# A change to a kernel

A Trainium2 kernel in Tile. Each change is traced through the code before it is run; then its result is given, and at the end why.

## The inputs

From the reference program:

~~~python
D_MODEL = 1024
BATCH = 1
SEQ = 1024
DEPTH = 1
CHUNK = 64
LEFT_CHUNKS = 8
BAND = (LEFT_CHUNKS + 1) * CHUNK
ATT_HEADS = 8
ATT_HEAD_DIM = 64
ATT_WIDTH = ATT_HEADS * ATT_HEAD_DIM
MAX_REL = 128
LRU_WIDTH = D_MODEL
LRU_BLOCKS = 16
LRU_BLOCK = LRU_WIDTH // LRU_BLOCKS
CONV_WIDTH = 4
LRU_C = 8.0
D_FF = 2816
N_SUB = 3
EPS = 1e-6
PROJ_SIZES = (ATT_WIDTH, ATT_WIDTH, ATT_WIDTH, LRU_WIDTH, LRU_WIDTH, D_MODEL, D_MODEL)
PROJ_WIDTH = sum(PROJ_SIZES)
kernel_name = "hybrid_chunked_attn_rglru_macaron_block"
_drawn_inputs = setup_inputs
def setup_inputs(seed: int = 0) -> dict:
    key = jax.random.key(seed)
    ks = jax.random.split(key, 24)
    L, D, F, W = DEPTH, D_MODEL, D_FF, LRU_WIDTH
    nrm = lambda k, shape, fan_in: jax.random.normal(k, shape, jnp.float32) * (fan_in ** -0.5)
    u = jax.random.uniform(ks[20], (L, W), jnp.float32, 0.9, 0.999)
    p = u ** (1.0 / LRU_C)
    lam = jnp.log(p) - jnp.log1p(-p)
    return {
        "x": jax.random.normal(ks[0], (BATCH, SEQ, D), jnp.float32),
        "c": jax.random.normal(ks[1], (BATCH, D), jnp.float32),
        "w_ada": nrm(ks[2], (L, D, N_SUB * 3 * D), D) * 0.5,
        "b_ada": 0.02 * jax.random.normal(ks[3], (L, N_SUB * 3 * D), jnp.float32),
        "norm_pre": 1.0 + 0.05 * jax.random.normal(ks[4], (L, N_SUB, D), jnp.float32),
        "norm_post": 1.0 + 0.05 * jax.random.normal(ks[5], (L, N_SUB, D), jnp.float32),
        "ffn1_w_gu": nrm(ks[6], (L, D, 2 * F), D),
        "ffn1_w_down": nrm(ks[7], (L, F, D), F),
        "w_in": nrm(ks[8], (L, D, PROJ_WIDTH), D),
        "rel_bias": 0.5 * jax.random.normal(ks[9], (L, ATT_HEADS, 2 * MAX_REL + 1), jnp.float32),
        "conv_w": nrm(ks[10], (L, CONV_WIDTH, W), CONV_WIDTH),
        "conv_b": 0.02 * jax.random.normal(ks[11], (L, W), jnp.float32),
        "lru_wa": nrm(ks[12], (L, LRU_BLOCKS, LRU_BLOCK, LRU_BLOCK), LRU_BLOCK),
        "lru_ba": 0.02 * jax.random.normal(ks[13], (L, W), jnp.float32),
        "lru_wx": nrm(ks[14], (L, LRU_BLOCKS, LRU_BLOCK, LRU_BLOCK), LRU_BLOCK),
        "lru_bx": 0.02 * jax.random.normal(ks[15], (L, W), jnp.float32),
        "lru_lambda": lam,
        "w_att_o": nrm(ks[16], (L, ATT_WIDTH, D), ATT_WIDTH),
        "w_rec_o": nrm(ks[17], (L, W, D), W),
        "w_out": nrm(ks[18], (L, D, D), D),
        "ffn2_w_gu": nrm(ks[19], (L, D, 2 * F), D),
        "ffn2_w_down": nrm(ks[21], (L, F, D), F),
    }
def setup_inputs(seed=0):
    import zlib
    import numpy as np
    out = dict(_drawn_inputs(seed))
    spreads = {}
    factors = {'norm_post': 3.156, 'rel_bias': 3.193, 'conv_b': 3.043, 'lru_ba': 26.935, 'lru_bx': 8.0}
    for name, (base, spread) in spreads.items():
        noise = np.random.default_rng([zlib.crc32(name.encode()), seed]).standard_normal(out[name].shape)
        drawn = base * np.exp(spread * noise) if base else spread * noise
        out[name] = __import__('jax').numpy.asarray(drawn.astype(out[name].dtype))
    for name, factor in factors.items():
        out[name] = (out[name] * factor).astype(out[name].dtype)
    return out
~~~

## The kernel

This version passes the check below. Parts that the changes do not touch are left out, as marked.

~~~python
from contextlib import ExitStack
from functools import partial
from types import SimpleNamespace
import concourse.bass as bass
import concourse.tile as tile
from concourse import mybir
from concourse.masks import make_identity
from concourse._compat import with_exitstack
F32 = mybir.dt.float32
F32R = mybir.dt.float32r
BF16 = mybir.dt.bfloat16
AF = mybir.ActivationFunctionType
ALU = mybir.AluOpType
PE_ENGINE = mybir.EngineType.PE
CORE_ENGINES = {PE_ENGINE, mybir.EngineType.DVE, mybir.EngineType.Activation, mybir.EngineType.Pool}
ALL_ENGINES = {
    mybir.EngineType.PE, mybir.EngineType.DVE, mybir.EngineType.Activation, mybir.EngineType.Pool, mybir.EngineType.SP
}
PSUM = bass.MemoryType.PSUM
DRAM = bass.MemoryType.DRAM
P = 128
S = 1024
D = 1024
KB = D // P
SB = S // P
DFF = 2816
NF = DFF // P
HEADS = 8
HD = 64
AW = 512
EPS = 1e-6
# ... lines 32 to 44 stand in the diff
def kernel_body(
    ctx: ExitStack,
    tc: tile.TileContext,
    x, c, w_ada, b_ada, norm_pre, norm_post, ffn1_w_gu, ffn1_w_down, w_in, rel_rows,
    conv_w, conv_b, lru_wa, lru_ba, lru_wx, lru_bx, lru_lambda, w_att_o, w_rec_o,
    w_out, ffn2_w_gu, ffn2_w_down, out,
    upto: int = 3,
):
    nc = tc.nc
    x = x[0]
    out = out[0]
    w_ada = w_ada[0]
    w_in = w_in[0]
    cpool = ctx.enter_context(tc.tile_pool(name="cpool", bufs=1))
    hpool = ctx.enter_context(tc.tile_pool(name="hpool", bufs=16))
    wpool = ctx.enter_context(tc.tile_pool(name="wpool", bufs=4))
    pool = ctx.enter_context(tc.tile_pool(name="pool", bufs=1))
    dpool = ctx.enter_context(tc.tile_pool(name="dpool", bufs=1, space=DRAM))
    cnt = [0]
    tmp = [None]
    def nm(s):
        cnt[0] += 1
        return f"{s}_{cnt[0]}"
    def t4(name, dtype=F32, shape=(P, 1024)):
        return pool.tile(list(shape), dtype, tag="t4", bufs=22, name=nm(name))
    def tu(name, dtype=F32, shape=(P, 1024)):
        return tmp[0].tile(list(shape), dtype, tag="u", bufs=3, name=nm(name))
    def tv(name, shape=(P, 512)):
        return tmp[0].tile(list(shape), F32, tag="v", bufs=2, name=nm(name))
    def small(name, n=1):
        return cpool.tile([P, n], F32, tag=f"small{n}", bufs=12 if n == 1 else 2, name=nm(name))
    ident = cpool.tile([P, P], F32, name="ident")
    make_identity(nc, ident)
    ones_r = cpool.tile([P, P], F32R, name="ones_r")
    nc.vector.tensor_scalar(ones_r, ident, 0.0, 1.0, op0=ALU.mult, op1=ALU.add)
    ones = ones_r.bitcast(F32)
    nhalf = cpool.tile([P, 1], F32, name="nhalf")
    nc.vector.memset(nhalf, -0.5)
    ps = [None]
    nbank = [6]
    def bank(name):
        return ps[0].tile([P, 512], F32, tag="ps", bufs=nbank[0], name=nm(name))
    tr_home = ["tr"]
    def trbank(name):
        if tr_home[0] == "ps":
            return bank(name)
        return ps[0].tile([P, 512], F32, tag="tr", bufs=2, name=nm(name))
    colsA = cpool.tile([P, 104], F32, name="colsA")
    colsB = cpool.tile([P, 64], F32, name="colsB")
    def load_columns():
        rowsC = tu("rowsC", shape=(P, P))
        nc.sync.dma_start(rowsC[0:8, :], c.rearrange("o (k p) -> (o k) p", p=P))
        rowsA = tu("rowsA", shape=(P, P))
        nc.sync.dma_start(rowsA[0:72, :], b_ada.rearrange("o (k p) -> (o k) p", p=P))
        nc.sync.dma_start(rowsA[72:96, :], norm_pre.rearrange("o s (k p) -> (o s k) p", p=P))
        pa = trbank("pa")
        nc.tensor.transpose(pa[:, 0:8], rowsC[0:8, :], ident[0:8, 0:8])
        nc.scalar.activation(c_act, pa[:, 0:8], AF.Silu)
        nc.tensor.transpose(pa[:, 8:104], rowsA[0:96, :], ident[0:96, 0:96])
        nc.vector.tensor_copy(colsA[:, 8:104], pa[:, 8:104])
        nc.vector.tensor_scalar(colsA[:, 16:24], colsA[:, 16:24], 1.0, None, op0=ALU.add)
    def load_columns_b():
        rowsB = tu("rowsB", shape=(P, P))
        nc.scalar.dma_start(rowsB[0:32, :], conv_w.rearrange("o j (k p) -> (o j k) p", p=P))
        for i, v in enumerate((conv_b, lru_ba, lru_bx, lru_lambda)):
            nc.scalar.dma_start(rowsB[32 + 8 * i : 40 + 8 * i, :], v.rearrange("o (k p) -> (o k) p", p=P))
        yield
        yield
        yield
        pb = trbank("pb")
        nc.tensor.transpose(pb[:, 0:64], rowsB[0:64, :], ident[0:64, 0:64])
        nc.vector.tensor_copy(colsB, pb[:, 0:64])
        yield
    def split(raw, hi, lo, eng=None):
        nc.scalar.copy(hi, raw)
        (eng or nc.vector).tensor_tensor(lo, raw, hi.bitcast(F32), op=ALU.subtract)
    def prep(src, shape, eng=None, spare=False):
        raw = wpool.tile(shape, F32, tag="raw", bufs=3, name=nm("raw"))
        nc.sync.dma_start(raw, src)
        if spare:
            hi, lo = t4("wh", F32R, shape), t4("wl", F32R, shape)
        else:
            hi = wpool.tile(shape, F32R, tag="wh", bufs=4, name=nm("wh"))
            lo = wpool.tile(shape, F32R, tag="wl", bufs=4, name=nm("wl"))
# ... lines 129 to 152 left out
    BANK = "needs a bank"
    def ada_acc(v, alloc):
        acc = alloc("acc")
        for k in range(KB):
            if raw_home[0] == "t4":
                raw = t4("rawa")
            elif raw_home[0] == "u":
                raw = tu("rawa")
            else:
                raw = wpool.tile([P, 1024], F32, tag="raw", bufs=3, name=nm("rawa"))
# ... lines 163 to 172 left out
    def ada_cols(v):
        acc = None
        for acc in ada_acc(v, tu):
# ... lines 176 to 194 left out
    def ada_load(j):
        raws = []
        for half in range(2):
            raw = t4("rawa", shape=(P, 4, 2, P))
# ... lines 199 to 231 left out
    def ada_gate(sub, res_w, alloc=tu):
# ... lines 233 to 239 left out
        bb = tu("bb")
        nc.sync.dma_start(bb, brow(b_ada[0, v * D : (v + 1) * D]))
        for h in range(2):
            sl = slice(h * 512, (h + 1) * 512)
            ah, al = (tmp[0].tile([P, 512], F32R, tag="junk", bufs=2, name=nm("acch")) for _ in range(2))
# ... lines 245 to 250 left out
        bb2 = tu("bb2")
# ... lines 252 to 257 left out
    at = [None]
    def bg(n=1, banks=True):
        for _ in range(n):
            while bgq and (banks or at[0] is not BANK):
                try:
                    at[0] = next(bgq[0])
# ... lines 264 to 277 left out
    def new_h():
        hh = [hpool.tile([P, S], F32R, tag="h", bufs=16, name=nm("hh")) for _ in range(KB)]
        hl = [hpool.tile([P, S], F32R, tag="h", bufs=16, name=nm("hl")) for _ in range(KB)]
# ... lines 281 to 284 left out
    def evac_h(sub, sh, k, pt, hh, hl, on_act, with_lo=True, eng=None):
# ... lines 286 to 288 left out
        h32 = tv("h32")
# ... lines 290 to 302 left out
    class Epilogue:
# ... lines 304 to 307 left out
        def fetch(self, sb, alloc=tu):
# ... lines 309 to 342 left out
        def drain(self, n, **kw):
            for _ in range(min(n, len(self.ready))):
                half, k = self.ready.pop(0)
                self.make(half, [self.y[half * 4 + i] for i in range(4)], (k,), **kw)
        def finish(self, head, wait=HEAD_WAIT):
            for i, _ in enumerate(head):
                if i >= wait or (self.ready and self.ready[0][0] == 0):
                    self.drain(1)
                if i == 0:
                    self.update(SB - 3)
                    self.update(SB - 2)
                    self.norm(SB - 3)
                if i == 2:
                    self.update(SB - 1)
                    self.norm(SB - 2)
                if i == 5:
                    self.norm(SB - 1)
            self.drain(KB)
        def push_last(self, sb, y, pd):
# ... lines 362 to 366 left out
            junk = [tmp[0].tile([P, D], BF16, tag="junk", bufs=2, name=nm("junk")) for _ in range(2)]
# ... lines 368 to 380 left out
    def mm3(dst, w, kk, xhk, xlk, sh, first, last):
        sl = slice(sh * 512, (sh + 1) * 512)
        wh, wl = w
        nc.tensor.matmul(dst, wh[:, kk, :], xhk[:, sl], start=first, stop=False)
        nc.tensor.matmul(dst, wh[:, kk, :], xlk[:, sl], start=False, stop=False)
        nc.tensor.matmul(dst, wl[:, kk, :], xhk[:, sl], start=False, stop=last)
    def proj(w, xh, xl, shs=(0, 1), n=KB):
        dst = [bank("pj") for _ in shs]
# ... lines 389 to 392 left out
    ORDER = (1, 2, 6, 5, 7, 3, 4)
    def ffn(sub, w_gu, w_down, hh, hl, xin, xout):
# ... lines 395 to 398 left out
        direct = DIRECT[sub]
# ... lines 400 to 403 left out
        def gate_mul(fb, sh, pg, pu, alloc):
            a32 = alloc("a32", shape=(P, 512))
# ... lines 406 to 408 left out
        def load(fb, i):
            if fb >= NF or (fb, i) in wts or (fb, i) in raws:
                return
            spare = fb == 2 and sub == 0
            shape = [P, KB, P]
            if spare or fb > direct and i == 1:
                raw = t4("sr", F32, shape)
            elif fb == 1 and sub == 0:
                raw = tu("sr", F32, shape)
            else:
                raw = wpool.tile(shape, F32, tag="raw", bufs=3, name=nm("raw"))
            c0 = i * DFF + fb * P
            nc.sync.dma_start(raw, w_gu[:, c0 : c0 + P].rearrange("(k p) n -> p k n", p=P))
            raws[fb, i] = raw, spare
        def cut(fb, i):
            if (fb, i) not in raws:
                return
            raw, spare = raws.pop((fb, i))
            shape = [P, KB, P]
            if spare:
                hi, lo = t4("sh", F32R, shape), t4("sl", F32R, shape)
            else:
                hi = wpool.tile(shape, F32R, tag="wh", bufs=4, name=nm("wh"))
                lo = wpool.tile(shape, F32R, tag="wl", bufs=4, name=nm("wl"))
            split(raw, hi, lo, nc.gpsimd if fb < direct and sub == 0 or fb == 1 else nc.vector)
            wts[fb, i] = hi, lo
        def part(fb, sh, k):
            for i in range(2):
                if k == 0:
                    acc[fb, sh, i] = bank("pj")
                mm3(acc[fb, sh, i], wts[fb, i], k, hh[k], hl[k], sh, k == 0, k == KB - 1)
        def finish(fb, sh, alloc=None):
            gate_mul(fb, sh, acc.pop((fb, sh, 0)), acc.pop((fb, sh, 1)), alloc or tv)
        def fetch_raw():
            for i in range(2):
                load(0, i)
            load(1, 0)
        def fetch(n):
            for fb in range(n):
                for i in range(2):
                    load(fb, i)
                    cut(fb, i)
        hs, dif = {}, {}
        def sums():
            recon = {}
            def whole(kk):
                if kk < 4:
                    recon[kk] = top, bot = t4("top"), t4("bot")
                    for dst, k in ((top, kk), (bot, kk + 4)):
                        nc.gpsimd.tensor_tensor(dst, hh[k].bitcast(F32), hl[k].bitcast(F32), op=ALU.add)
            whole(0)
            yield
            for kk in range(4):
                top, bot = recon.pop(kk)
                w_, x_, y_, z_ = top[:, h1], top[:, h2], bot[:, h1], bot[:, h2]
                def high(i, s32):
                    hs[i, kk] = t4("hs", F32R, (P, 2, 512))
                    nc.scalar.copy(hs[i, kk][:, 0], s32)
                def low(i, s32):
                    t = hs[i, kk]
                    nc.vector.tensor_tensor(t[:, 1], s32, t[:, 0].bitcast(F32), op=ALU.subtract)
                s1, s2 = tv("hsum"), tv("hsum")
                nc.vector.tensor_tensor(s1, x_, w_, op=ALU.subtract)
                high(5, s1)
                whole(kk + 1)
                nc.vector.tensor_tensor(s2, z_, s1, op=ALU.subtract)
                high(6, s2)
                yield
                low(5, s1)
                nc.vector.tensor_tensor(y_, y_, s2, op=ALU.subtract)
                high(4, y_)
                yield
                low(6, s2)
                nc.vector.tensor_tensor(z_, z_, x_, op=ALU.subtract)
                yield
                low(4, y_)
                dif[kk] = z_
                yield
        def differences(kk):
            nc.scalar.copy(hh[kk][:, h2], dif[kk])
            nc.vector.tensor_tensor(hl[kk][:, h2], dif[kk], hh[kk][:, h2].bitcast(F32), op=ALU.subtract)
        summing = sums()
        def sum_step(n=1):
            for _ in range(n):
                next(summing, None)
        def moving(i, kk):
            if i in (4, 5, 6):
                t = hs[i, kk]
                return t[:, 0], t[:, 1]
            k, sl = {1: (kk, h1), 2: (kk + 4, h1), 3: (kk + 4, h2), 7: (kk, h2)}[i]
            return hh[k][:, sl], hl[k][:, sl]
        mixed, first_sum = {}, {}
        first_of = [None]
        def mix(fb, i):
            if fb >= NF:
                return
            g, u = raws[fb, 0][0], raws[fb, 1][0]
            a, b, c, e = g[:, :4], g[:, 4:], u[:, :4], u[:, 4:]
            def pool(out, p, q, op):
                nc.gpsimd.tensor_tensor(out, p, q, op=op)
            if i == 1:
                s1 = first_sum[fb] = tv("wsum", shape=(P, 4, P))
                pool(s1, c, e, ALU.add)
                pool(c, a, c, ALU.subtract)
            s1 = first_sum[fb]
            src = {1: a, 2: b, 6: a, 5: s1, 7: c, 3: b, 4: e}[i]
            if i == 6:
                pool(a, s1, a, ALU.subtract)
            tag = ("wh", "wl")[ORDER.index(i) % 2]
            t = wpool.tile([P, 2, 4, P], F32R, tag=tag, bufs=4, name=nm("wm"))
            nc.scalar.copy(t[:, 0], src)
            nc.vector.tensor_tensor(t[:, 1], src, t[:, 0].bitcast(F32), op=ALU.subtract)
            if i == 6:
                pool(b, b, a, ALU.subtract)
            mixed[fb, i] = t
        def product(fb, i, dst, first, last):
            t = mixed.pop((fb, i))
            for kk in range(4):
                xh, xl = moving(i, kk)
                nc.tensor.matmul(dst, t[:, 0, kk, :], xh, start=first and kk == 0, stop=False, skip_group_check=True)
                nc.tensor.matmul(dst, t[:, 0, kk, :], xl, start=False, stop=False, skip_group_check=True)
                nc.tensor.matmul(dst, t[:, 1, kk, :], xh, start=False, stop=last and kk == 3, skip_group_check=True)
        def block(fb, after):
            act, uv, pp = t4("act"), t4("mixes"), tu("pp", shape=(P, 512))
            low, upp, u, v = act[:, h1], act[:, h2], uv[:, h1], uv[:, h2]
            chain, b2 = bank("psX"), bank("psY")
            def vec(out, p, q, op=ALU.add):
                nc.vector.tensor_tensor(out, p, q, op=op)
            def run(i, dst, first):
                product(fb, i, dst, first, True)
            run(1, chain, True)
            nc.scalar.copy(u, chain)
            after(1)
            run(2, b2, True)
            vec(u, b2, u)
            nc.scalar.activation(low, u, AF.Silu)
            after(2)
            run(6, chain, False)
            nc.scalar.copy(v, chain)
            after(6)
            b3 = bank("psZ")
            run(5, b3, True)
            nc.scalar.copy(pp, b3)
            after(5)
            run(7, chain, False)
            vec(pp, chain, pp)
            after(7)
            run(3, b3, False)
            vec(v, b3, v)
            nc.scalar.activation(upp, v, AF.Silu)
            vec(upp, upp, pp, ALU.mult)
            after(3)
            run(4, chain, False)
            vec(low, low, chain, ALU.mult)
            after(4)
            nc.sync.dma_start(act_d[fb * P : (fb + 1) * P, :], act)
            if fb % 2 == 0:
                first_of[0] = act
            elif fb - 1 >= direct:
                kept[fb - 1, fb] = first_of[0], act
        def head():
            for fb in range(2):
                for k in range(KB):
# ... lines 572 to 613 stand in the diff
            load(direct + 1, 1)
            for fb in range(direct, NF):
                def after(i):
                    mix(fb + 1, i)
                    next(jobs, None)
                    if i == 3:
                        if next(early, BANK) is BANK and sub == 0:
                            raw_home[0] = "u"
                            bg(1)
                            raw_home[0] = "raw"
                    if fb == NF - 1 and i in ORDER[4:]:
                        units.fetch(ORDER[4:].index(i) + 1)
                ready[0] = fb
                block(fb, after)
                for i in range(2):
                    raws.pop((fb + 1, i), None)
                    load(fb + 2, i)
            ready[0] = NF
        PAIRS = NF // 2
        STREAM = (1, 2, 6, 5, 7, 3, 4)
        act_of = {1: (act_d, 0, 0), 2: (act_d, 1, 0), 4: (act_d, 1, 1), 6: (act_s, 0, 0),
                  7: (act_s, 0, 1), 3: (act_s, 1, 0), 5: (act_s, 1, 1)}
        down_of = {1: (w_down, 0, 0), 2: (w_down, 1, 0), 3: (w_down, 1, 1), 5: (down_s, 0, 0),
                   7: (down_s, 0, 1), 4: (down_s, 1, 0), 6: (down_s, 1, 1)}
        ready = [0]
        def rows(t, fb):
            return t[fb * P : (fb + 1) * P, :]
        kept = {}
        def pair_load(j, weights):
            if not weights and (2 * j, 2 * j + 1) in kept:
                return kept.pop((2 * j, 2 * j + 1))
            src = w_down if weights else act_d
            top, bot = t4("top"), t4("bot")
            nc.sync.dma_start(top, rows(src, 2 * j))
            nc.sync.dma_start(bot, rows(src, 2 * j + 1))
            return top, bot
        def pair_steps(j, weights, top, bot):
            t1, t2, b1, b2 = top[:, h1], top[:, h2], bot[:, h1], bot[:, h2]
            add, sub_ = ALU.add, ALU.subtract
            if weights:
                return (t1, t2, t1, sub_), (t2, b2, t2, sub_), (b2, b2, t1, sub_), (b1, b1, b2, sub_)
            return (b2, t2, b2, add), (t2, t1, t2, sub_), (t1, b2, t1, sub_), (b1, b1, t1, sub_)
        def all_sums():
            reload_ = [j for j in range(PAIRS) if 2 * j < direct]
            todo = [(j, True) for j in range(PAIRS)]
            for n, j in enumerate(reload_):
                todo.insert(2 * n + 2, (j, False))
            later = [j for j in range(PAIRS) if j not in reload_]
            n, loaded, ending = 0, [], []
            def step(hurry=False):
                nonlocal n
                n += 1
                while ending and (hurry or ending[0][0] + 2 <= n):
                    _, dst, j, tiles = ending.pop(0)
                    for k in range(2):
                        nc.scalar.dma_start(rows(dst, 2 * j + k), tiles[k])
                if todo and not loaded and not ending:
                    loaded.append((*todo[0], *pair_load(*todo.pop(0))))
            step()
            yield
            yield
            while todo or loaded or later:
                if later and ready[0] > 2 * later[0] + 1:
                    j = later.pop(0)
                    job = j, False, *pair_load(j, False)
                elif loaded:
                    job = loaded.pop()
                else:
                    step()
                    yield
                    continue
                for o, p, q, op in pair_steps(*job):
                    nc.gpsimd.tensor_tensor(o, p, q, op=op)
# ... lines 687 to 691 left out
        class Units:
# ... lines 693 to 699 left out
            def load(self, n):
                while self.loaded < min(n, len(self.order)):
                    p, j = self.order[self.loaded]
                    if self.loaded % 2 and p in STREAM[:4]:
                        raw = t4("rawd", F32, (P, 2, 512))
                    else:
                        raw = wpool.tile([P, 2, 512], F32, tag="raw", bufs=3, name=nm("rawd"))
                    for o, (t, k, half) in enumerate((act_of[p], down_of[p])):
                        nc.sync.dma_start(raw[:, o], rows(t, 2 * j + k)[:, (h1, h2)[half]])
                    self.raws[p, j] = raw
                    self.loaded += 1
            def fetch(self, n):
                self.load(n)
# ... lines 713 to 722 left out
            def take(self, p, j, ahead):
                n = self.order.index((p, j)) + 1
                self.load(n + ahead + (2 if p in STREAM[:3] else 0))
# ... lines 726 to 728 left out
        def down_phase(make, ahead):
# ... lines 730 to 740 left out
            yacc = {}
            def copy(sb, sl, src):
                if sb not in yacc:
                    yacc[sb] = t4("yacc")
                nc.scalar.copy(yacc[sb][:, sl], src)
            def add(sb, sl, src):
                nc.vector.tensor_tensor(yacc[sb][:, sl], yacc[sb][:, sl], src, op=ALU.add)
            reads = {
                1: ((copy, 0, h1),), 2: ((add, 0, h1),), 6: ((copy, 0, h2),),
                5: ((copy, half, h2), (add, 0, h2)), 7: ((add, half, h2),), 3: ((add, 0, h2),),
            }
            chain = [bank("px"), bank("px"), trbank("px"), trbank("px")]
            tr_home[0], raw_home[0] = "ps", "t4"
            for p in STREAM[:-1]:
                own = p in (1, 6, 7)
                dst = chain if own else [bank("pv") for _ in range(4)]
                for j in range(PAIRS):
                    ops = units.take(p, j, 3)
                    for i in range(half):
                        mm(dst[i], i, ops, j == 0 and p not in (6, 7), j == PAIRS - 1)
                    next(jobs, None)
                    bg(1, own)
                if p == 2:
                    for _ in jobs:
                        pass
                if p == 6:
                    bg_flush()
                    raw_home[0] = "raw"
                if p == 7:
                    for n in range(half):
                        epi.fetch(n, tu if n < 3 else t4)
                    epi.fetch(SB - 1, t4)
                for op, sb0, sl in reads[p]:
                    for i in range(half):
                        op(sb0 + i, sl, dst[i])
            p = STREAM[-1]
            for j in range(KEPT_FROM):
                ops = units.take(p, j, 3)
                for i in range(half):
                    mm(chain[i], i, ops, False, False)
                if j == 0:
                    units.fetch(len(units.order))
                puts, updates, norms = FIRST_HALF[j]
                for n in puts:
                    epi.put(n, yacc[n])
                for n in updates:
                    epi.update(n)
                for n in norms:
                    epi.norm(n)
            last_steps = {4: ((), (), 0), 5: ((4,), (), 3), 6: ((5,), (4,), 5), 7: ((6,), (5,), KB)}
            for i in range(half):
                sb = half + i
                for j in range(KEPT_FROM, PAIRS):
                    mm(chain[i], i, units.got[p, j], False, j == PAIRS - 1)
                if tail and i == half - 1:
                    epi.push_last(sb, yacc[sb], chain[i])
                    break
                copy(sb, h1, chain[i])
                epi.put(sb, yacc[sb])
                updates, norms, n_out = last_steps[sb]
                for n in updates:
                    epi.update(n)
                for n in norms:
                    epi.norm(n)
                if ahead:
                    ahead.fetch(i + 1)
                    epi.drain(n_out, on_act=(1, 1))
                epi.fetch(sb + 1)
            tr_home[0] = "tr"
            if ahead:
                epi.finish(ahead.head(), L_WAIT)
        def run(make, next_phase=None, started=0):
            with tc.manual_schedule(engines=CORE_ENGINES):
# ... lines 814 to 820 stand in the diff
    lru = {}
    def lru_constants():
        lam = colsB[:, 56:64]
        def col(n):
            return cpool.tile([P, KB], F32, name=f"sp_{n}")
        ax, ee, den, s_, s2, pl = (col(n) for n in ("ax", "ee", "den", "s", "s2", "pl"))
        base = col("base")
        nc.vector.memset(base, 2.718281828459045)
        v = nc.vector
        v.tensor_scalar(ax, lam, -1.0, None, op0=ALU.mult)
        v.tensor_tensor(ax, ax, lam, op=ALU.min)
        nc.gpsimd.tensor_tensor(ee, base, ax, op=ALU.pow)
        yield
        v.tensor_scalar(den, ee, 2.0, None, op0=ALU.add)
        v.reciprocal(den, den)
        v.tensor_tensor(s_, ee, den, op=ALU.mult)
        v.tensor_tensor(s2, s_, s_, op=ALU.mult)
        v.tensor_scalar(pl, s2, 1.0 / 15, 1.0 / 13, op0=ALU.mult, op1=ALU.add)
        for q in (11, 9, 7, 5, 3, 1):
            v.tensor_tensor(pl, pl, s2, op=ALU.mult)
            v.tensor_scalar(pl, pl, 1.0 / q, None, op0=ALU.add)
        v.tensor_tensor(pl, pl, s_, op=ALU.mult)
        v.tensor_scalar(ax, lam, -1.0, 0.0, op0=ALU.mult, op1=ALU.max)
        v.scalar_tensor_tensor(pl, pl, 2.0, ax, op0=ALU.mult, op1=ALU.add)
        cp, cm, ha, hx = (col(n) for n in ("cp", "cm", "ha", "hx"))
        v.tensor_scalar(cp, pl, 4.0, None, op0=ALU.mult)
        v.tensor_scalar(cm, pl, -4.0, None, op0=ALU.mult)
        v.tensor_scalar(ha, colsB[:, 40:48], 0.5, None, op0=ALU.mult)
        v.tensor_scalar(hx, colsB[:, 48:56], 0.5, None, op0=ALU.mult)
        lru.update(cp=cp, cm=cm, ha=ha, hx=hx)
    def mixer_constants():
        yield from load_columns_b()
        yield from lru_constants()
        yield
    def lru_phase(hh, hl, tail):
        rec_h, rec_l = [], []
        def gate_w(b):
            raw = wpool.tile([P, 2, P], F32, tag="raw", bufs=3, name=nm("rawg"))
            nc.gpsimd.memset(raw, 0.0)
            for i, w in enumerate((lru_wa, lru_wx)):
                for j in range(2):
                    nc.sync.dma_start(raw[j * HD : (j + 1) * HD, i, j * HD : (j + 1) * HD], w[0, 2 * b + j])
            hi = wpool.tile([P, 2, P], F32R, tag="wh", bufs=4, name=nm("gh"))
            lo = wpool.tile([P, 2, P], F32R, tag="wl", bufs=4, name=nm("gl"))
            split(raw, hi, lo)
            return hi, lo
        def xr_part(b, sh, pj, st):
            sl = slice(sh * 512, (sh + 1) * 512)
            if sh == 0:
                st["xr"], st["xc"] = tu("xr"), t4("xc")
            nc.scalar.copy(st["xr"][:, sl], pj)
            nc.scalar.activation(
                st["xc"][:, sl], pj, AF.Identity,
                bias=colsB[:, 32 + b : 33 + b], scale=colsB[:, 24 + b : 25 + b],
            )
        def conv(b, st):
            xr, xc = st["xr"], st["xc"]
            for d in (1, 2, 3):
                col = (3 - d) * 8 + b
                nc.vector.scalar_tensor_tensor(
                    xc[:, d:], xr[:, : S - d], colsB[:, col : col + 1], xc[:, d:], op0=ALU.mult, op1=ALU.add
                )
            st["xh"], st["xl"] = [], []
            for sh in range(2):
                sl = slice(sh * 512, (sh + 1) * 512)
                h = tmp[0].tile([P, 512], F32R, tag="v", bufs=2, name=nm("xch"))
                l = tmp[0].tile([P, 512], F32R, tag="junk", bufs=2, name=nm("xcl"))
                nc.scalar.copy(h, xc[:, sl])
                nc.vector.tensor_tensor(l, xc[:, sl], h.bitcast(F32), op=ALU.subtract)
                st["xh"].append(h)
                st["xl"].append(l)
        def yr_part(b, sh, pj, st):
            sl = slice(sh * 512, (sh + 1) * 512)
# ... lines 894 to 896 left out
            if sh == 1:
                st["g"] = tu("g")
# ... lines 899 to 932 left out
        st = [dict() for _ in range(KB)]
# ... lines 934 to 953 left out
        def rest():
            for kind, part in (("x", xr_part), ("y", yr_part)):
                (pj,) = proj(wts.got[kind, 0], hh, hl, (1,))
                part(0, 1, pj, st[0])
# ... lines 958 to 982 left out
    def rec_out_phase(hh, hl, rec_h, rec_l, wts, part):
        def gate(n):
            tg = tu("tg")
# ... lines 986 to 989 left out
        for n in range(KB):
# ... lines 991 to 998 left out
            nc.sync.dma_start(part[n * P : (n + 1) * P, :], tg)
            bg(4)
        bg_flush()
    def att_phase(hh, hl, wts0, tg_dram, n_ga):
# ... lines 1003 to 1009 left out
        ):
# ... lines 1011 to 1081 left out
            def vproj(half, out_t):
                vt = []
                for sp in range(4):
                    pv = bank("pv")
                    for j in range(2):
                        tk = slice((2 * sp + j) * P, (2 * sp + j + 1) * P)
                        dst = pv[:, j * 256 : (j + 1) * 256]
                        for k in range(KB):
                            wh, wl = wts["v", half, k // 4]
                            kk = k % 4
                            for i, (a, b) in enumerate(((hh, wh), (hh, wl), (hl, wh))):
                                nc.tensor.matmul(
                                    dst, a[k][:, tk], b[:, kk, :], start=k == 0 and i == 0, stop=k == KB - 1 and i == 2
# ... lines 1095 to 1205 left out
            def weight_of(p):
                return sum({"qk": 96.0, "v": 96.0, "ga": 48.0}[k] for k, _ in plan[p])
            with tc.manual_schedule(engines={PE_ENGINE}):
                load_bias(0)
                for _ in qk(0, qkt):
                    pass
                pe_next = scores(units[0])
                for _ in vproj(0, vts):
# ... lines 1214 to 1216 left out
                def fill(share):
                    nonlocal gen, credit
                    credit += share
                    while gen is not None and credit > 0:
                        try:
                            credit -= next(gen)
# ... lines 1223 to 1257 left out
    def merge_phase(hh, hl, att_h, att_l, tg_dram, n_ga, part):
# ... lines 1259 to 1270 left out
        def gate(n):
            tg = tu("tga")
# ... lines 1273 to 1279 left out
        for i, n in enumerate(order):
            tg = nxt
            pr = tu("part")
            nc.sync.dma_start(pr, part[n * P : (n + 1) * P, :])
# ... lines 1284 to 1295 left out
    def out_phase(mh, ml, xin, xout, make, ahead):
# ... lines 1297 to 1318 left out
        def group(sh, dh, between):
            po = [bank("po") for _ in range(4)]
# ... lines 1321 to 1329 left out
        with tc.manual_schedule(engines=CORE_ENGINES):
# ... lines 1331 to 1353 left out
            epi.finish(ahead.head())
    def startup(f1, hh, hl):
# ... lines 1356 to 1359 left out
        def ld(*items):
            for it in items:
# ... lines 1362 to 1366 left out
                else:
                    f1.load(it[1], it[2])
# ... lines 1369 to 1403 left out
        f1.cut(0, 0)
# ... lines 1405 to 1409 left out
        chain_seq(1, 1)
        f1.cut(0, 1)
        f1.part(0, 0, 0)
        mv(1)
        f1.cut(1, 0)
        h = h_act(0, 1)
        h_lo(0, 1, h)
        trans(0, 2)
        f1.part(0, 0, 1)
        ld(("w", 2, 0), ("w", 2, 1), ("a", 3), ("a", 4))
        f1.cut(1, 1)
        chain(2, 0)
        chain(2, 1)
        f1.part(1, 0, 0)
        mv(2)
        h = h_act(0, 2)
        h_lo(0, 2, h)
        f1.part(1, 0, 1)
        trans(0, 3)
        ld(("a", 5))
        f1.cut(2, 0)
        chain(3, 0)
        chain(3, 1)
        f1.cut(2, 1)
        f1.part(0, 0, 2)
        f1.part(1, 0, 2)
        mv(3)
        h = h_act(0, 3)
        ld(("a", 6))
        chain(4, 0)
        h_lo(0, 3, h)
        chain(4, 1)
        f1.part(2, 0, 0)
        f1.part(2, 0, 1)
        f1.part(2, 0, 2)
        trans(0, 4)
        chain(5, 0)
        later = {3: [("a", 7), ("x", 4), ("x", 5)], 4: [("x", 6), ("x", 7)], 5: [("w", 3, 0)], 6: [("w", 3, 1)]}
        for j in range(3, KB):
            f1.part(0, 0, j)
            if j + 1 < KB:
                mv(j + 1)
                h = h_act(0, j + 1)
            ld(*later.get(j, ()))
            if j + 2 < KB:
                chain(j + 2, 1)
            if j + 1 < KB:
                h_lo(0, j + 1, h)
            if j + 3 < KB:
                chain(j + 3, 0)
            if j in (3, 4):
                for sb in (2 * j - 2, 2 * j - 1):
                    mean_x(sb)
            if j in (4, 5):
                for sb in (2 * j - 4, 2 * j - 3):
                    norm_x(sb, True)
            if j == 7:
                h_lo(1, 0, h_act(1, 0, True))
            f1.part(1, 0, j)
            f1.part(2, 0, j)
            if j + 2 < KB:
                trans(0, j + 2)
            else:
                trans(1, j - 6)
        f1.finish(0, 0, tu)
        h_lo(1, 1, h_act(1, 1, True))
        trans(1, 2)
        for k in range(KB):
            f1.part(0, 1, k)
            if k + 2 < KB:
                h_lo(1, k + 2, h_act(1, k + 2, k % 2 == 0))
            if k < 2:
                f1.finish(k + 1, 0, tu)
# ... lines 1483 to 1492 stand in the diff
        for h in range(HEADS):
            row = rel_rows[h : h + 1, :]
            src = bass.AP(tensor=row.tensor, offset=row.offset, ap=[[0, P], [1, 767]])
            nc.sync.dma_start(relrep[h : h + 1, :].rearrange("o (r t) -> (o r) t", t=767), src)
    x1 = dpool.tile([S, D], F32, name="x1")
    x2 = dpool.tile([S, D], F32, name="x2")
    early = mixer_constants()
    with tc.tile_pool(name="psA", bufs=1, space=PSUM) as psA, tc.tile_pool(name="tmpA", bufs=1) as tmpA:
        ps[0], tmp[0] = psA, tmpA
        with tc.manual_schedule(engines=ALL_ENGINES):
            hh, hl = new_h()
            f1 = ffn(0, ffn1_w_gu, ffn1_w_down, hh, hl, x, out if upto == 1 else x1)
            startup(f1, hh, hl)
        skew_bias_rows()
        bgq.extend([ada_gate(0, 0.5), ada_cols(3), ada_cols(4)])
        if upto == 1:
            f1.run(None, None, 3)
            return
        nxt = new_h()
        lru_run = lru_phase(*nxt, rec_specs())
        f1.run(lambda sh, xhs, ks, **kw: make_h(1, sh, xhs, *nxt, ks, **kw), lru_run, 3)
        hh, hl = nxt
        rec_h, rec_l, wts = lru_run.rest()
        part = dpool.tile([D, S], F32, name="part")
        tg_dram = dpool.tile([D, S], F32, name="tg_dram")
        bgq.extend([ada_cols(6), ada_cols(7), ada_gate(1, 1.0), ada_gate(2, 0.5)])
        rec_out_phase(hh, hl, rec_h, rec_l, wts, part)
    n_ga = sum(GATES)
    att_h, att_l = att_phase(hh, hl, wts, tg_dram, n_ga)
    with tc.tile_pool(name="psB", bufs=1, space=PSUM) as psB, tc.tile_pool(name="tmpC", bufs=1) as tmpC:
        ps[0], tmp[0] = psB, tmpC
        nbank[0] = 6
        load_gate(1)
        mh, ml = merge_phase(hh, hl, att_h, att_l, tg_dram, n_ga, part)
        nxt = new_h()
        f2 = ffn(2, ffn2_w_gu, ffn2_w_down, *nxt, x2, out)
        out_phase(mh, ml, x1, x2, lambda sh, xhs, ks: make_h(2, sh, xhs, *nxt, ks), f2)
        load_gate(2)
        f2.run(None, None, 2)
_INS = ['x', 'c', 'w_ada', 'b_ada', 'norm_pre', 'norm_post', 'ffn1_w_gu', 'ffn1_w_down', 'w_in', 'rel_rows',
        'conv_w', 'conv_b', 'lru_wa', 'lru_ba', 'lru_wx', 'lru_bx', 'lru_lambda', 'w_att_o', 'w_rec_o',
        'w_out', 'ffn2_w_gu', 'ffn2_w_down']
_OUTS = [((1, 1024, 1024), 'float32')]
def _layout(inputs):
    import numpy as _np
    d = {k: _np.ascontiguousarray(v) for k, v in inputs.items()}
    rb = d.pop("rel_bias")[0]
    far = _np.repeat(rb[:, 256:257], 512, axis=1)
    d["rel_rows"] = _np.ascontiguousarray(_np.concatenate([far, rb[:, 255:0:-1]], axis=1))
    return d
def kernel(**inputs):
    import concourse.bacc as _bacc
    import concourse.tile as _tile
    import numpy as _np
    from concourse import mybir as _mybir
    from concourse.bass_utils import run_bass_kernel_spmd as _run
    data = _layout(inputs)
    nc = _bacc.Bacc("TRN2", target_bir_lowering=False, num_devices=1, dynamic_dma_scratch_size=1024)
    arrays, args = {}, []
    for name in _INS:
        a = data[name]
        arrays[f"in_{name}_dram"] = a
        args.append(nc.dram_tensor(f"in_{name}_dram", a.shape, _mybir.dt.from_np(a.dtype), kind="ExternalInput").ap())
    for i, (shape, dtype) in enumerate(_OUTS):
        dt = _mybir.dt.from_np(_np.dtype(dtype))
        args.append(nc.dram_tensor(f"out_{i}_dram", shape, dt, kind="ExternalOutput").ap())
    with _tile.TileContext(nc) as tc:
        kernel_body(tc, *args)
    r = _run(nc, [arrays], core_ids=[0])
    got = tuple(r.results[0][f"out_{i}_dram"] for i in range(len(_OUTS)))
    return got[0]
~~~

## The check

Each version is built for the chip and then run in the instruction-level simulator with its race detector on. The run must end, and the outputs must be finite and agree with the reference within bounds. A version can fail by a data race, a semaphore race, a deadlock, NaN or inf, wrong values, a read of memory that it has not written, or a refusal by the build. The simulator fills memory that was never written with NaN and refuses most reads of bytes that still belong to an earlier tile. Tile gives a tile its slot at its first write; tiles of one tag take their slots in the order in which the code first writes them, while other ready work may be reordered; a deadlock over slots is found when the kernel is built.

## Change 1, to the kernel above

~~~diff
--- before.py
+++ after.py
@@ -32,13 +32,12 @@
 NEG = -1e30
 HEAD_WAIT = 8
 LATE = 6
-FIRST_NEEDS = (1,) * 8
 L_WAIT = 11
 SHARE = (3, 4, 4, 5, 5)
 LEFT = 40.0
 GATES = (2, 0, 2, 4)
 NORM_ACT = ()
-DIRECT = {0: 4, 2: 3}
+DIRECT = {0: 3, 2: 2}
 KEPT_FROM = 5
 FIRST_HALF = (((0, 1), (), ()), ((2, 3), (0,), ()), ((), (1, 2), ()), ((), (3,), (0, 1)), ((), (), (2, 3)))
 @with_exitstack
@@ -572,42 +571,31 @@
                     part(fb, 0, k)
                     yield
                 finish(fb, 0)
+            for i in range(2):
+                load(direct, i)
             for fb in range(2):
                 for k in range(KB):
                     part(fb, 1, k)
                     sum_step()
+                    if fb == 1 and direct == 2:
+                        need_step(k)
                 finish(fb, 1)
+        def first_needs():
+            for i in ORDER[:4]:
+                mix(direct, i)
+                yield
+            sum_step(100)
+            for kk in range(4):
+                differences(kk)
+                yield
+            for i in ORDER[4:]:
+                mix(direct, i)
+                yield
+        needs = first_needs()
+        def need_step(k):
+            if k % 2 == 1:
+                next(needs)
         def up_phase(started):
-            for fb in range(started, direct):
-                for i in range(2):
-                    load(fb, i)
-                    cut(fb, i)
-            for i in range(2):
-                load(direct, i)
-            for fb in range(started, direct):
-                for k in range(KB):
-                    part(fb, 0, k)
-                    sum_step()
-                finish(fb, 0)
-            def first_needs():
-                sum_step(100)
-                for i in ORDER[:4]:
-                    mix(direct, i)
-                    yield
-                for kk in range(4):
-                    differences(kk)
-                    yield
-                for i in ORDER[4:]:
-                    mix(direct, i)
-                    yield
-            needs = first_needs()
-            for fb in range(started, direct):
-                for k in range(KB):
-                    part(fb, 1, k)
-                    if fb == direct - 1 and k < len(FIRST_NEEDS):
-                        for _ in range(FIRST_NEEDS[k]):
-                            next(needs)
-                finish(fb, 1)
             for _ in needs:
                 pass
             load(direct + 1, 0)
@@ -814,7 +802,7 @@
                 up_phase(started)
                 down_phase(make, next_phase)
         return SimpleNamespace(
-            run=run, load=load, cut=cut, part=part, finish=finish, sum_step=sum_step,
+            run=run, load=load, cut=cut, part=part, finish=finish, sum_step=sum_step, need_step=need_step,
             fetch_raw=fetch_raw, fetch=fetch, head=head,
         )
     C_Q, C_K, C_V, C_XR, C_YR, C_GA, C_GR = 0, 512, 1024, 1536, 2560, 3584, 4608
@@ -1483,10 +1471,14 @@
             if k + 3 < KB:
                 trans(1, k + 3)
         f1.finish(0, 1)
+        for i in range(2):
+            f1.load(3, i)
         for fb in (1, 2):
             for k in range(KB):
                 f1.part(fb, 1, k)
-                f1.sum_step()
+                f1.sum_step(2 if fb == 1 and k >= 4 else 1)
+                if fb == 2:
+                    f1.need_step(k)
             f1.finish(fb, 1)
     relrep = dpool.tile([HEADS, P * 767], F32, name="relrep")
     def skew_bias_rows():
~~~

### Trace

1. Hunks in order.
- Constants: `FIRST_NEEDS` goes; `DIRECT` becomes `{0: 3, 2: 2}`.
- `head()`: loads raws `(direct, 0/1)` (tag "raw", 3 slots) before the sh=1 parts, and calls `need_step(k)` when `fb == 1 and direct == 2`.
- `first_needs` moves to ffn level. Its first four mixes now come before `sum_step(100)`. `need_step` advances it at odd k. Tags: "wh"/"wl" (4 each), "v" (2), "t4" (22).
- `up_phase`: the loops over `range(started, direct)` go, and the rest of `needs` is drained at its top.
- The namespace exports `need_step`.
- `startup`: `f1.load(3, i)`, doubled sum steps for fb=1, k>=4, and `need_step(k)` for fb=2.

2. Removed loops. f1 is run with `started` 3 and `direct` 3; f2 with 2 and 2. `range(started, direct)` would be empty in both, so no direct block is lost. `FIRST_NEEDS` was read only in the removed block among the printed lines. `needs` and `need_step` are bound in `ffn` before any generator runs. This closes.

3. Raws for the first mixed block. `mix(3, ...)` reads `raws[3, 0][0]` and `raws[3, 1][0]`. In startup `later` already holds `("w", 3, 0)` and `("w", 3, 1)`, so the new `f1.load(3, i)` returns at `(fb, i) in raws`, provided those items are the ones reaching the `else` call of `f1.load`; either way the raws exist before fb=2. `fb > direct and i == 1` is 3 > 3, false, so both are wpool "raw" tiles of [P, KB, P]. For f2, `load(2, i)` also goes to "raw" and precedes the first `need_step`. This closes.

4. `wh`/`wl` slots. In startup `wts` of blocks 0 and 1 fill four wh and four wl; block 2 is spare in t4. Mixes 1, 6, 7, 4 use wh and 2, 5, 3 use wl. The first four mixes want two wh and two wl, which block 0 releases after `part(0, 1, 7)`, earlier in the code. In `head()` the mixes run at fb=1, after block 0's sh=1 parts. Tile size is 2*4*128*4 = 4 KiB, the same as [P, 8, 128]. No trouble here.

5. Do `differences` overwrite `hh[kk][:, h2]` too early? `first_needs` is at its fourth yield after k=7 (calls at k=1, 3, 5, 7). The next `next` is `for _ in needs` in `up_phase`, after all sh=1 parts were issued. `sum_step(100)` still stands before `differences`, so every `dif[kk]` exists. This closes.

6. The moved order puts `mix` among unfinished `sums()`. Both use tag "v": `s1, s2 = tv("hsum"), tv("hsum")` and `s1 = first_sum[fb] = tv("wsum", ...)`, with `tv` giving `tag="v", bufs=2`. Count of `sums()`: one yield after `whole(0)`, then four per kk. So call 1 is `whole(0)`; the kk trip starts at call 2+4kk: calls 2, 6, 10, 14. The last work is call 17. `wsum` is written by `pool(s1, c, e, ALU.add)` in mix 1, read in mix 6, and last read in mix 5 through `src` (ScalarE copy, then VectorE subtract). So it holds a slot from k=1 to k=7.

7. Startup by hand. fb=1 gives 4 + 8 = 12 calls. fb=2, k=0 is call 13; k=1 is call 14, which writes s1 and s2 of kk=3 and fills both slots. Then mix 1 at k=1 wants wsum. Can it get a slot? GpSimd waits for s1(3), whose last reader is `low(5, s1)` at call 15, on VectorE. Between them on VectorE stands only mix 1's `t[:, 1]` subtract, whose source is `a`, not wsum. VectorE passes on, s1(3) is freed, and wsum is granted. s2(3) is freed at call 16, k=3. No later hsum exists, and `finish(2, 1)` comes after mix 5. Startup gets through.

8. `head()` by hand for f2, `direct` = 2. Here `sum_step()` is single throughout. fb=0 gives calls 1 to 8. fb=1 at k gives call 9+k.
- k=1: call 10 writes s1(2) and s2(2); both slots taken. `need_step(1)` runs mix 1; wsum waits for s1(2), freed by `low(5, s1)` at call 11 (k=2). As in step 7 it gets that slot.
- k=3: call 12, `low(6, s2)` frees s2(2). Mix 2 reads b only.
- k=4: call 13, `low(4, y_)`, no "v" tile.
- k=5: call 14 starts kk=3: `s1, s2 = tv("hsum"), tv("hsum")`. s1(3) takes the slot of s2(2). `nc.vector.tensor_tensor(s2, z_, s1, ...)` is the first write of s2(3) and needs a second slot: one is wsum, the other s1(3).

9. Can either be freed before that VectorE instruction? s1(3) is read by s2's own subtract and by `low(5, s1)` at call 15 (k=6), both at or after it on VectorE. wsum is read by mix 6 (issued at k=5, after `sum_step`) and by mix 5 (k=7), whose `nc.vector.tensor_tensor(t[:, 1], src, ...)` has `src` = wsum. That also stands behind s2's write on VectorE. So the first write of s2(3) waits on a release that needs a later VectorE instruction.

10. Might VectorE be reordered so that mix 5 goes first? f2's head is consumed by `epi.finish(ahead.head())` inside `with tc.manual_schedule(engines=CORE_ENGINES)` in `out_phase`, and CORE_ENGINES holds `mybir.EngineType.DVE`. VectorE keeps code order there, and the Trainium skill's PSUM page states the VectorE queue is strict FIFO. Mix 5's subtract cannot overtake.

11. Could the `sums()` of f2 have advanced earlier, shifting the count? The only printed callers of `sum_step` are startup on f1, `head()` and `first_needs`. `whole` needs both halves of f2's hh, which are complete only around the head, so an earlier call in the left-out lines is not expected. In the former code `sum_step(100)` came before the first mix, so wsum never lived beside an hsum pair; that ordering has gone, and only startup received doubled steps.

12. Weighing. Startup, raws, wh/wl and `differences` close. The f2 head holds a circular wait over the two "v" slots: s2(3) waits for wsum or s1(3), and both need VectorE work queued after s2(3). It arises on every schedule that keeps VectorE order and is met while the kernel is built, before any value is computed. The expected result is a deadlock over slots.

Verdict before the run: it deadlocks (chance of passing: 4 in 100).

### Result

The version deadlocked.

~~~text
DeadlockException: Deadlock detected!
Tile raw_2328_13289 (needed by I-13290, InstDMACopy from kernel.py::420) is waiting for a slot of tag 'raw' of pool 'wpool' (bufs=3); all of that tag's slots are held by raw_2263_12918, raw_2264_12920, raw_2308_13145.
Tile hsum_2297_13085 (needed by I-13089, InstTensorTensor from kernel.py::473) is waiting for a slot of tag 'v' of pool 'tmpC' (bufs=2); all of that tag's slots are held by hsum_2296_13084, wsum_2292_13044.
If the tiles on a line above must be live at the same time, raise bufs= for their tag or give some of them another tag.
  line 1551, in kernel: with _tile.TileContext(nc) as tc:
~~~

## Trying a fix

Steps 8 to 10 found it: `hsum_2297_13085`, wanted by I-13089, is s2 of kk=3; `hsum_2296_13084` is its s1 and `wsum_2292_13044` mix 1's sum. The `raw_2328_13289` line follows from the stalled mixes. A repair must put call 14 before mix 1 in `head()`.

~~~diff
--- before.py
+++ after.py
@@ -577,5 +577,5 @@
                 for k in range(KB):
                     part(fb, 1, k)
-                    sum_step()
+                    sum_step(2 if fb == 0 and k >= 4 else 1)
                     if fb == 1 and direct == 2:
                         need_step(k)
~~~

Block 0 now makes 12 calls, so block 1 reaches call 14 at k=1, just before mix 1, as in startup. `wsum` then takes the slot freed by `low(5, s1)` at call 15, and no later hsum exists. The "t4" tiles are wanted sooner, though all fall within the head anyway. The remaining risks are left-out lines that hold "t4" slots, and a later fault in the shortened direct phase that this deadlock hid. Chance of passing: 85 in 100.

The patched version passed the check.

The run confirms that calling the sums twice in block 0's last four steps clears both waits; the patched version was not run on a chip. The patch cures the fault for the check. It gives up the one-call spacing of the sums there. "A repair must put call 14 before mix 1" is too strong: the message itself offers another tag or more `bufs`.

## Why change 1 failed

The deciding rule is in the code and the message: tag `v` has two slots (`tag="v", bufs=2`), and a waiting tile gets one only when an earlier holder is released. Here both releases lay behind the waiting write on VectorE, whose order `manual_schedule` holds. In the former kernel `sum_step(100)` ran before the first mix, so `wsum` never stood beside a new hsum pair.

On a chip. The build stops while the instructions are being ordered, so no program exists and nothing reaches a chip.

The trace in hindsight. The verdict was right, by the right cause. Steps 8 and 9 decided it, and step 10 closed the way out. The tile numbers agree with the count: after `wsum_2292` come mix 1's tile, the `hs` tile of call 11, mix 2's tile, then 2296 and 2297. Step 3 left open which branch loads block 3 in startup, and step 11 leaned on unprinted lines for the absence of earlier calls; the message settles step 11, since the stuck pair falls where that count puts it. For tag `v` the message names only pool `tmpC`, which fits step 7's finding that startup gets through. The trace did not foresee the `raw` line. It named no second fault, and the pass of the patched version shows none.

To carry over. When a generator that takes a long-lived tile from a small tag is interleaved with another that takes pairs from the same tag, count the live tiles call by call in each caller. Doubling the steps in one caller does not cover the other.
